# A change to a kernel

A Trainium2 kernel in raw Bass. Each change is traced through the code before it is run; then its result is given, and at the end why.

## The inputs

From the reference program:

~~~python
D_MODEL = 1024
BATCH = 1
SEQ = 512
DEPTH = 2
DEC_BATCH = 8
DEC_SEQ = 8
PAST_LEN = 1024
PAGE_SIZE = 128
N_AB = (DEPTH + 1) // 2
N_C = DEPTH // 2
HA = 4
DVA = D_MODEL // (2 * HA)
DQA = DVA // 2
HB = 4
DKB = D_MODEL // (2 * HB)
DVB = DKB
HC = 8
KVC = 2
DHC = D_MODEL // HC
HI = 8
DI = 64
HX = 4
DHX = D_MODEL // HX
N_MEM = 256
D_FF = 256 * ((8 * D_MODEL // 3 + 255) // 256)
CONV_W = 3
ROPE_THETA = 500000.0
ROT_DIV = 4
Q_BLOCK = 128
HGRN_CHUNK = 64
DSA_TOPK_MAX = 256
EPS = 1e-6
AB_SPLITS = (2 * HA * DQA, 2 * HA * DQA, HA * DVA, HB * DKB, HB * DKB, HB * DVB, HB * DVB)
C_SPLITS = (HC * DHC, KVC * DHC, KVC * DHC, HI * DI, DI, HI)
AB_WIDTH = sum(AB_SPLITS)
C_WIDTH = sum(C_SPLITS)
kernel_name = 'hybrid_diffattn_hgrn2_dsa_decode_step'
~~~

The reference program's inputs, by name, type and shape:

~~~text
x_prompt: float32 [1, 512, 1024]
x_sample: float32 [8, 8, 1024]
cache_diff_k: float32 [1, 80, 128, 4, 128]
cache_diff_v: float32 [1, 80, 128, 4, 128]
state_hgrn: float32 [1, 8, 4, 128, 128]
cache_dsa_k: float32 [1, 80, 128, 2, 128]
cache_dsa_v: float32 [1, 80, 128, 2, 128]
cache_dsa_ik: float32 [1, 80, 128, 64]
cache_mem_k: float32 [2, 8, 256, 4, 256]
cache_mem_v: float32 [2, 8, 256, 4, 256]
state_ffn_conv: float32 [2, 8, 2, 2816]
page_table: int32 [8, 8]
mem_prompt: float32 [1, 256, 1024]
norm_mix: float32 [2, 1024]
w_in_ab: float32 [1, 1024, 3584]
diff_lq1: float32 [1, 64]
diff_lk1: float32 [1, 64]
diff_lq2: float32 [1, 64]
diff_lk2: float32 [1, 64]
diff_subln: float32 [1, 128]
hgrn_lb_logits: float32 [2, 512]
hgrn_onorm: float32 [1, 128]
w_out_ab: float32 [1, 1024, 1024]
w_in_c: float32 [1, 1024, 2120]
idx_k_norm: float32 [1, 64]
w_out_c: float32 [1, 1024, 1024]
norm_x: float32 [2, 1024]
norm_mem: float32 [2, 1024]
w_xq: float32 [2, 1024, 1024]
w_xk: float32 [2, 1024, 1024]
w_xv: float32 [2, 1024, 1024]
w_xo: float32 [2, 1024, 1024]
norm_ffn: float32 [2, 1024]
w_ffn_in: float32 [2, 1024, 5632]
conv_ffn_w: float32 [2, 3, 2816]
conv_ffn_b: float32 [2, 2816]
w_ffn_out: float32 [2, 2816, 1024]
norm_final: float32 [1024]
~~~

## The kernel

This version passes the check below. Parts that the changes do not touch are left out, as marked.

~~~python
import math
import numpy as np
import concourse.bass as bass
from concourse import mybir
from contextlib import ExitStack
D = 1024
SEQ = 512
NB, TS = 8, 8
NSAMP = NB * TS
TOK = SEQ + NSAMP
NTILE = 5
PAST, PAGE = 1024, 128
# ... lines 13 to 16 left out
KC = D // 128
FC = DFF // 128
NMEM = 256
EPS = 1e-6
# ... lines 21 to 23 left out
COLS = [(i * 128, 128) for i in range(4)] + [(SEQ, NSAMP)]
# ... lines 25 to 37 left out
        at, n = CONST[name]
# ... lines 39 to 81 left out
        self.who = []
    def add(self, w):
        self.who.append(w)
        return len(self.who) - 1
# ... lines 86 to 94 left out
        return sum(1 for x in self.who[:n] if x)
    def count(self, w, n):
        return sum(1 for x in self.who[:n] if x == w)
class Chain:
    def __init__(self, eng, sem):
        self.eng, self.sem, self.n = eng, sem, 0
# ... lines 101 to 104 left out
def build(nc, A, O):
    f32, bf16, u8, i32, f32r = (mybir.dt.float32, mybir.dt.bfloat16, mybir.dt.uint8, mybir.dt.int32, mybir.dt.float32r)
    ALU, ACT, AX = mybir.AluOpType, mybir.ActivationFunctionType, mybir.AxisListType
    NW, NV, NC_ = 5, 3, 3
    NBANK = 6
    AW = 16640
    ctx = ExitStack()
    with ctx:
# ... lines 113 to 124 left out
        def two(name, shape):
            with nc.sbuf_tensor(name, shape, f32) as plain:
# ... lines 127 to 133 left out
        C = sb("C", [128, NC_, 2048])
        arena, arena_r = two("arena", [128, AW])
        spare, spare_r = two("spare", [128, 3072])
        gains = sb("gains", [128, 8, 10])
# ... lines 138 to 144 left out
        def const(name, rows=128):
# ... lines 146 to 177 left out
        oflat = oT[:, :, :].rearrange("p c t -> p (c t)")
        hflat = hT[:, :, :].rearrange("p c t -> p (c t)")
        xflat = xr[:, :, :].rearrange("p c t -> p (c t)")
        def chunks(*parts):
            at = [(v, c) for v in parts for c in range(v.shape[1])]
            return lambda k: at[k][0][:, at[k][1], :]
        hX = chunks(hH[:, :, :]), chunks(xL[:, :, :])
        def plain(v):
            return v.bitcast(f32)
        junk = oflat[:, 0:1024]
        ss, ms, sd, rstd = (stat[:, 8 * i:8 * i + 5] for i in range(4))
# ... lines 189 to 193 left out
        hsd, hrs = misc[:, 16:21], misc[:, 24:29]
        mem_ss, mem_ms, mem_sd, mem_rs = (misc[:, 32 + 2 * i:34 + 2 * i] for i in range(4))
# ... lines 196 to 202 left out
        L = {
# ... lines 204 to 220 left out
            "gu": oflat[:, 4 * TOK:8 * TOK].rearrange("p (e c t) -> p e c t", e=2, c=2),
            "gs": gs_t[:, :].rearrange("p (b w) -> p b w", b=8), "conv_out": oflat[:, 0:DFF],
# ... lines 223 to 233 stand in the diff
            "sels": region(12160 + 576, 288).bitcast(bf16), "expb": region(12160 + 1120, 256).bitcast(bf16),
# ... lines 235 to 250 stand in the diff
        oL_ab, oL_x, oL_c = low(12032, KC), low(3328, KC), (low(7424, 4), low(14048, 4))
        oX_ab, oX_x = (chunks(oH[:, :, :]), chunks(oL_ab)), (chunks(oH[:, :, :]), chunks(oL_x))
# ... lines 253 to 263 stand in the diff
        x_in = [sem(f"x_in{i}") for i in range(NTILE)]
# ... lines 265 to 267 left out
        rows_in = sem("rows_in")
        w_full = [sem(f"w_full{i}") for i in range(NW)]
        hi_done = sem("hi_done")
        lo_pool = sem("lo_pool")
        lo_done = sem("lo_done")
        w_free = sem("w_free")
# ... lines 274 to 277 left out
        proj_act = sem("proj_act")
        proj_dve = sem("proj_dve")
        tr_done = sem("tr_done")
        tr_act = sem("tr_act")
        tr_dve = sem("tr_dve")
        squares = sem("squares")
        means = sem("means")
        roots = sem("roots")
        rstds = sem("rstds")
# ... lines 287 to 302 left out
        stores = sem("stores")
        kv_in = sem("kv_in")
        swapped = sem("swapped")
        handoff = {k: sem(k) for k in ("lam_in", "lam_e", "decay_d", "decay_e", "qk_ready", "qk_used", "f_ready", "logf",
                                       "relu_done", "relu_used", "isc_done", "silu_done", "prod_done", "act_hi", "rest_done", "h_hi", "o_raw", "o_hi",
                                       "sq_done", "onorm_mean", "onorm_root", "onorm_rs",
                                       "onorm_done", "gate_done", "wz_ready", "kd_ready",
                                       "mem_sq", "mem_mean", "mem_root", "mem_rstd", "isc_out", "lists", "q_ready", "qz_ready")}
        def halves(w, cols, nk=KC):
# ... lines 312 to 314 left out
        def slot_view(t, ring, n):
            _, _, nk, cols = stream[n]
            width = sum(z - a for a, z in cols)
            return t[:, n % ring, 0:nk * width].rearrange("p (k c) -> p k c", c=width)
        blk = lambda a, b, step=512: [[(i, min(i + step, b))] for i in range(a, b, step)]
        HALF = ((0, FH), (FH, FC))
        ORDER = {}
        stream = []
        def add(name, w, blocks, nk=KC):
# ... lines 324 to 340 stand in the diff
                                                       for j in range(a, z)])
                add(f"down{l}{part}", A["w_ffn_out"][l][a * 128:z * 128, :], blk(0, D, 256), z - a)
# ... lines 343 to 351 left out
        CL = []
# ... lines 353 to 370 left out
        LOADS, at = [], 0
# ... lines 372 to 385 left out
        def rest(name, *names):
            nonlocal at
            at -= NW
            mark = len(LOADS)
            weights(name, *names)
            del LOADS[mark:mark + NW]
        def ffn(l):
# ... lines 393 to 399 stand in the diff
        rest("c_qkv", "xk1", "xv1")
# ... lines 401 to 408 left out
        assert sorted(n for kind, n in LOADS if kind == "w") == list(range(len(stream)))
# ... lines 410 to 431 left out
        def _(sp):
# ... lines 433 to 446 left out
            for kind, n in LOADS:
                if kind == "w":
                    load_weights(n)
                    continue
# ... lines 451 to 463 stand in the diff
                for n in range(a, z):
                    pool.wait_ge(hi_done, n + 1)
                    nc.gpsimd.tensor_tensor(slot_view(WL, NW, n), slot_view(W, NW, n), plain(slot_view(WH, NV, n)),
                                            ALU.subtract).then_inc(lo_pool, 1)
            def swap_lists():
                pool.wait_ge(handoff["lists"], 1)
# ... lines 470 to 478 stand in the diff
            pool.wait_ge(pages_in, 16)
            first_kc = next(n for n, (kind, _, _) in enumerate(CL) if kind == "kc")
            first_ik = next(n for n, (kind, _, _) in enumerate(CL) if kind == "ik")
            def add_squares(name):
                _, sq, acc = NORMS[name]
                for b in range(1, 4):
                    k = NORM_AT[name] * 3 + b
                    pool.wait_ge(x_sq, 4 * NORM_AT[name] + b + 1)
                    if b > 1:
                        pool.wait_ge(sq_added, k - 1)
# ... lines 489 to 500 stand in the diff
            spread_queries(1)
# ... lines 502 to 504 left out
        def _(pe):
            S = {"w": 0, "c": 0, "job": 0, "phase": 0, "xn": 0, "release": 0}
            pj, tj = Turns(), Turns()
            mm, tp = nc.tensor.matmul, nc.tensor.transpose
            def barrier():
                S["phase"] += 1
                pe.drain().then_inc(phase["pe"], 1)
                for e in ("act", "dve"):
                    pe.wait_ge(phase[e], S["phase"])
# ... lines 514 to 520 left out
            def open_tr(who):
                n = tj.add(who)
                if n >= 2:
                    w = tj.who[n - 2]
                    pe.wait_ge(tr_act if w == "A" else tr_dve, tj.count(w, n - 1))
                return tbank(n)
# ... lines 527 to 538 left out
            def slots_of(b):
                for s, (_, k0, nk, _) in enumerate(b):
                    n = S["w"]
                    S["w"] += 1
                    split_ready(pe, n)
                    yield slot_view(WH, NV, n), slot_view(WL, NW, n), k0, nk, s == 0, s == len(b) - 1
# ... lines 545 to 609 left out
            def turn_keys(mk):
                for g in range(4):
                    tr_unit("A", [((2 * c + m) * 128, mk[:, m, (2 * g + c) * 128:(2 * g + c + 1) * 128])
                                  for c in range(2) for m in range(2)])
            def turn_rows(src, tiles):
                for i in tiles:
                    for e in range(2):
                        tr_unit("D", [(c * 128, src[:, i, (4 * e + c) * 128:(4 * e + c + 1) * 128]) for c in range(4)])
# ... lines 618 to 730 left out
            def as_values(b, s):
                for half in range(2):
# ... lines 733 to 737 left out
                    if half == 0:
                        pe.drain().then_inc(c_free, 1)
# ... lines 740 to 743 left out
                S["release"] = 1
# ... lines 745 to 755 stand in the diff
                    if i == 4 and h > 4:
                        continue
                    u = open_bank("D")
                    for e in range(H):
                        lhs = (HK if h == 0 else QKs[n % 2])[:, e, c0:c0 + rows]
                        rhs = (HQ if h == 0 else QKs[n % 2])[:, e, c0:c0 + rows]
# ... lines 762 to 767 stand in the diff
                tr_unit("A", [(e * 128, QK[:, e, c0:c0 + rows]) for e in range(H)])
# ... lines 769 to 799 left out
            for c in range(KC):
# ... lines 801 to 805 left out
                mm(s[:, 512:576], const("ones"), L["sq"][:, c % 2, 512:576], start=True, stop=True).then_inc(handoff["onorm_mean"], 1)
            barrier()
            project_features("ab_out", oX_ab, "D")
            def cross_and_ffn(l, before):
# ... lines 810 to 830 stand in the diff
# ... lines 831 to 875 left out
                def xs_values(j, s):
                    for b in range(NB):
# ... lines 878 to 885 left out
                        if b < NB - 1:
# ... lines 887 to 894 stand in the diff
                project_features(f"xo{l}", oX_x, "D")
                def gate_columns(at):
# ... lines 897 to 899 left out
                    pe.wait_ge(rows_in, ROWS[f"ffn{l}"])
# ... lines 901 to 923 left out
            def tr_unit2(who, c):
# ... lines 925 to 927 left out
                ins.then_inc(tr_done, 1)
            cross_and_ffn(0, "ab_out")
            ready = normed("down01")
            def norm_and_memory(at, k0):
                if (at, k0) == (0, 4):
# ... lines 933 to 939 stand in the diff
# ... lines 940 to 963 left out
            for p in range(NB // 2):
# ... lines 965 to 982 left out
# ... lines 983 to 990 stand in the diff
# ... lines 991 to 1061 left out
        def _(act):
# ... lines 1063 to 1067 left out
            def ahead(k):
                while S["split"] < min(k, len(stream)):
                    n = S["split"]
                    S["split"] += 1
                    act.wait_ge(w_full[n % NW], w_target(n))
                    if n >= NV:
                        act.wait_ge(w_free, n - NV + 1)
                    fn(slot_view(WH, NV, n), slot_view(W, NW, n), ACT.Copy).then_inc(hi_done, 1)
            def blocks(name):
                for b in ORDER[name]:
                    ahead(S["slot"] + len(b) + 2)
                    S["slot"] += len(b)
                    yield b
                ahead(S["slot"] + 3)
            def barrier(stored=True):
                if S["stores"] and stored:
                    act.wait_ge(stores, 16 * S["stores"])
                S["phase"] += 1
                act.drain().then_inc(phase["act"], 1)
                for e in ("pe", "dve"):
                    act.wait_ge(phase[e], S["phase"])
            def store(dst, src):
                S["stores"] += 1
                act.dma_start(dst, src).then_inc(stores, 16)
            def load(dst, src):
                act.dma_start(dst, src).then_inc(rows_in, 16)
# ... lines 1094 to 1101 left out
            def tr(who):
                n = tj.add(who)
                if who != "A":
                    return None
                act.wait_ge(tr_done, n + 1)
                return tbank(n)
# ... lines 1108 to 1137 left out
            def roots_by_token():
                t = tr("A")
                fn(hsd[:, 0:4], t[:, 0:8:2], ACT.Sqrt, bias=eps_col, scale=1 / 8)
                fn(hsd[0:64, 4:5], t[0:64, 8:9], ACT.Sqrt, bias=eps_col[0:64], scale=1 / 8).then_inc(tr_act, 1)
            def squares_of(src, tiles, scratch, sums=ss, done=squares):
                for i, (c0, rows) in enumerate(tiles):
                    ins = fn(scratch[0:rows, :], src[0:rows, i, :], ACT.Square, accum_out=sums[0:rows, i:i + 1])
                    if i < len(tiles) - 1:
# ... lines 1146 to 1151 stand in the diff
            def take_roots():
                S["means"] += 1
                act.wait_ge(means, S["means"])
                fn(sd, ms, ACT.Sqrt).then_inc(roots, 1)
            def copies(name, tiles, dst, scale, before=None, after=None):
                for b, ((a, z), _) in enumerate(zip(dst, blocks(name), strict=True)):
                    if before:
                        before(b)
                    for i, (c0, rows) in enumerate(tiles):
                        for v in banks("A", 1):
                            fn(a(i)[0:rows], v[0:rows, 0:z], ACT.Copy, scale=scale[0:rows, i:i + 1]).then_inc(proj_act, 1)
                    if after:
                        after(b)
# ... lines 1165 to 1256 left out
            def past_outs(j):
                tr("D")
                tr_copy("A", PT[:, 4:8, :], view=lambda t: t.rearrange("p (c q) -> p c q", c=4))
# ... lines 1260 to 1272 stand in the diff
                load(L["S0"][:, g], A["state_hgrn"][0, g].rearrange("h k v -> k h v"))
# ... lines 1274 to 1286 stand in the diff
            for i, (c0, rows) in enumerate(COLS):
# ... lines 1288 to 1308 left out
            def high(c):
                act.wait_ge(handoff["o_raw"], c + 1)
                fn(oH[:, c, :], xr[:, c, :], ACT.Copy).then_inc(handoff["o_hi"], 1)
            square(0)
            square(1)
            for c in range(KC):
# ... lines 1315 to 1318 left out
                if c % 4 == 3:
                    act.wait_ge(handoff["onorm_root"], c + 1)
                    four = xr[:, c - 3:c + 1, :]
                    fn(four, four, ACT.Exp, scale=-0.5).then_inc(handoff["onorm_rs"], 1)
# ... lines 1323 to 1366 stand in the diff
                    for h in range(H):
                        ins = fn(p[:, h * 256:h * 256 + 256], s[:, h * 256:h * 256 + 256], ACT.Exp, bias=nms[n][:, h:h + 1],
                                 scale=256 ** -0.5, accum_out=sms[n][:, h:h + 1])
# ... lines 1370 to 1409 left out
                for part, (a, z) in enumerate(HALF):
                    pj.align(3)
                    for j, _ in enumerate(blocks(f"up{l}{part}")):
# ... lines 1413 to 1425 left out
                        if j == 0 and part == 1:
                            act.wait_ge(w_free, w_down0[l])
                        fn(aH[:, j, :], sil[:, k % 2], ACT.Copy).then_inc(handoff["act_hi"], 1)
                    residual(f"down{l}{part}", conv_rows if part else None)
            def turn_back(half):
                for i, (c0, rows) in enumerate(COLS):
# ... lines 1432 to 1457 stand in the diff
                if i < NTILE - 1:
# ... lines 1459 to 1462 left out
            act.wait_ge(means, S["means"])
            fn(sd, ms, ACT.Sqrt).then_inc(roots, 1)
# ... lines 1465 to 1498 left out
            for b, _ in enumerate(blocks("c_qkv")):
                for i, (c0, rows) in enumerate(COLS):
                    for v in banks("A", 1):
                        r = hrs[0:rows, i:i + 1]
                        if b < 2:
                            fn(L["c_tm"][0:rows, i, 512 * b:512 * b + 512], v[0:rows], ACT.Copy, scale=r).then_inc(proj_act, 1)
# ... lines 1505 to 1519 stand in the diff
            store(O["dsa_k_s"].rearrange("b t h d -> (b t) (h d)"), L["c_tm"][0:64, 4, 1024:1280])
# ... lines 1521 to 1532 left out
            def cs_prep(p):
                for bb in range(2):
                    for g in range(2):
                        tr("D")
# ... lines 1537 to 1544 stand in the diff
            roots_by_token()
# ... lines 1546 to 1556 left out
        def _(dve):
            S = {"phase": 0, "job": 0, "norms": 0, "rstds": 0}
            pj, tj = Turns(), Turns()
# ... lines 1560 to 1562 left out
            def ahead(k):
# ... lines 1564 to 1570 stand in the diff
            def blocks(name):
                for b in ORDER[name]:
                    ahead(S["slot"] + len(b) + 2)
                    S["slot"] += len(b)
                    yield b
                ahead(S["slot"] + 3)
            def pass_by(name, units, between=None):
                for b, _ in enumerate(blocks(name)):
                    for i in range(units):
                        pj.add("A")
                    if b == 0 and between:
                        between()
            def barrier():
                S["phase"] += 1
                dve.drain().then_inc(phase["dve"], 1)
                for e in ("pe", "act"):
                    dve.wait_ge(phase[e], S["phase"])
# ... lines 1588 to 1595 left out
            def tr(who):
                n = tj.add(who)
                if who != "D":
                    return None
                dve.wait_ge(tr_done, n + 1)
                return tbank(n)
# ... lines 1602 to 1610 left out
            def norm(width=D):
                mean_squares(width)
                S["rstds"] += 1
                v_.reciprocal(rstd, sd).then_inc(rstds, 1)
# ... lines 1615 to 1620 left out
            def rstd_over_features():
                tr("A"), tr("A")
                dve.wait_ge(tr_act, tj.count("A", len(tj.who)))
                step(v_.reciprocal(rs[:, :], rs[:, :]))
            def rstd_by_token():
# ... lines 1626 to 1631 stand in the diff
                    both = xT[:, 2 * b:2 * b + 2, :]
                    v_.tensor_tensor(both, both, pair(), ALU.add).then_inc(proj_dve, 3)
                    if name in NORMS:
                        g = NORMS[name][0]
                        for c in (2 * b, 2 * b + 1):
                            gain = gains[:, c, g:g + 1]
# ... lines 1638 to 1795 left out
            def os_copy(dst):
                return lambda j, s: v_.tensor_copy(dst, s[:, 0:128]).then_inc(out_copied, 1)
            def as_turned(b):
                o = tr("D")[:, 0:128].rearrange("p (h m q) -> p h q m", h=H, m=4)[:, :, :, 0:2]
                v_.tensor_reduce(out=oT[:, 0:H, SEQ + 8 * b:SEQ + 8 * b + 8], in_=o, axis=AX.X, op=ALU.add).then_inc(tr_dve, 1)
            attend(NB, one_max(64 ** -0.5), as_normal, past_outs, os_copy(OSa), as_prep, turned=as_turned)
            barrier()
# ... lines 1803 to 1810 stand in the diff
# ... lines 1811 to 1846 left out
            for n in range(1, len(LEVELS)):
# ... lines 1848 to 1854 left out
                v_.tensor_tensor(q[:, :, :, 0:h], q[:, :, :, 0:h], cut(HK)[:, :, :, 0:h], ALU.mult)\
# ... lines 1856 to 1861 stand in the diff
                ins = v_.tensor_tensor(cut(QK), cut(B)[:, :, :, w - 1:w].to_broadcast([128, H, n, w]), cut(B), ALU.subtract)
# ... lines 1863 to 1918 left out
# ... lines 1919 to 1960 stand in the diff
# ... lines 1961 to 2048 left out
                    residual(f"down{l}{part}", conv_rows if part else None)
# ... lines 2050 to 2068 stand in the diff
            dve.wait_ge(rstds, S["rstds"])
            for i, (c0, rows) in enumerate(COLS):
                k = L["i_tm"][0:rows, i, 512:576]
                step(v_.scalar_tensor_tensor(out=k, in0=k, scalar=rstd[0:rows, i:i + 1], in1=L["ikn"][0:rows, :],
                                             op0=ALU.mult, op1=ALU.mult))
# ... lines 2074 to 2076 left out
                v_.tensor_copy(L["ikd"][0:rows, i], k.unsqueeze(1).to_broadcast([rows, 2, 64]))
            v_.tensor_copy(L["iqd"][0:64], L["i_tm"][0:64, 4, 0:512].rearrange("p (h d) -> p h d", h=8).unsqueeze(2)
                           .to_broadcast([64, 8, 2, 64]))
# ... lines 2080 to 2257 left out
    arrays, A, O = {}, {}, {}
# ... lines 2259 to 2261 left out
        A[name] = nc.dram_tensor(f"in_{name}", a.shape, mybir.dt.from_np(a.dtype), kind="ExternalInput").ap()
    for name, a in zip(("consts", "levels"), constants()):
        arrays[f"in_{name}"] = a
        A[name] = nc.dram_tensor(f"in_{name}", a.shape, mybir.dt.from_np(a.dtype), kind="ExternalInput").ap()
# ... lines 2266 to 2269 left out
        elif name in ("y_p", "diff_k_s", "diff_v_s", "hgrn_s", "dsa_k_s", "dsa_v_s", "dsa_ik_s"):
            ap = ap[0]
        elif name in ("mem_k", "mem_v", "conv_p"):
            ap = ap[:, 0]
        O[name] = ap
# ... lines 2275 to 2277 left out
~~~

## The check

Each version is built for the chip and then run in the instruction-level simulator with its race detector on. The run must end, and the outputs must be finite and agree with the reference within bounds. A version can fail by a data race, a semaphore race, a deadlock, NaN or inf, wrong values, a read of memory that it has not written, or a refusal by the build. The simulator fills memory that was never written with NaN and refuses most reads of bytes that still belong to an earlier tile.

## Change 1, to the kernel above

~~~diff
--- before.py
+++ after.py
@@ -223,11 +223,10 @@
             "i_tm": region(0, 5, 584), "iwT": region(2920, 64), "wz": region(2984, 320), "ikn": region(3560, 64),
             "ikj": region(3624, 64), "ikT": region(3688, TOK), "relup": region(4264, 2, 512), "IKT": region(5288, 2, 1024),
             "relu": region(7336, 2, 1088), "iqs": region(9512, 4, 64), "ropet_i": region(10024, 2, 256), "iqT": oT[:, 0:4, :],
-            "iqd": region(12160, 8, 2, 64), "ikd": region(13184, 5, 2, 64), "mem1": region(7336, 2, 1024), "junk1": region(5288, 1024),
+            "iqd": region(12160, 8, 2, 64), "ikd": region(13184, 5, 2, 64),
             "iscp": [region(14048, 256), region(14304, 384), region(14688, 512)], "iscs": region(15200, 576),
             "work": region(0, 576), "eq": region(576, 576), "rank": region(1152, 576), "top": region(16288, 8),
             "cnt": region(16296, 8), "tops": region(1728, 256), "tops_other": region(1984, 256), "pairs": region(2240, 257),
-            "kv_out": oflat[:, 0:2048].rearrange("p (m d) -> p m d", m=2),
             "c_tm": region(3328, 5, 1280), "v_c": region(9728, 5, 256), "kT_c": region(11008, 2, TOK), "qT_c": hT[:, :, :],
             "qs_c": region(13536, 8, 2, 32), "KT_c": region(3328, 4, 1024), "ropet_c": region(0, 2, 320),
             "selp": [region(12160 + a, n).bitcast(bf16) for a, n in ((0, 128), (128, 192), (320, 256))],
@@ -235,16 +234,20 @@
             "yT": xr[:, :, :], "y": [hflat[:, D * i:D * i + D] for i in range(4)] + [oflat[:, 3072:3072 + D]],
         }
         aH, aL = (arena_r[:, at:at + FH * TOK].rearrange("p (c t) -> p c t", t=TOK) for at in (0, FH * TOK))
-        mH, mR = (v[:, at:at + KC * NMEM].rearrange("p (c t) -> p c t", t=NMEM)
-                  for v, at in ((arena_r, 12032), (arena, 12032 + KC * NMEM)))
-        mL = arena_r[:, 12032 + KC * NMEM:12032 + 2 * KC * NMEM].rearrange("p (c t) -> p c t", t=NMEM)
-        mX = chunks(mH), chunks(mL)
         def by_chunk(v, n):
             return v.rearrange("p (c t) -> p c t", c=n)
-        m1H = by_chunk(spare_r[:, 0:2048], 8)
-        m1L = by_chunk(spare_r[:, 2048:3072], 4), by_chunk(arena_r[:, 11008:12032], 4)
-        m1R = by_chunk(spare[:, 2048:3072], 4), by_chunk(arena[:, 11008:12032], 4)
-        m1X = chunks(m1H), chunks(*m1L)
+        MEM_AT = (15360, 11008)
+        memH = by_chunk(spare_r[:, 0:2048], 8)
+        memL, memR = ([(by_chunk(v[:, 2048:3072], 4), by_chunk(w[:, at:at + 1024], 4)) for at in MEM_AT]
+                      for v, w in ((spare_r, arena_r), (spare, arena)))
+        memX = [(chunks(memH), chunks(*lo)) for lo in memL]
+        def mem_piece(t, u):
+            return t[u % 2][:, :, u // 2 * 128:u // 2 * 128 + 128]
+        def mem_high(u):
+            return memH[:, 4 * (u % 2):4 * (u % 2) + 4, u // 2 * 128:u // 2 * 128 + 128]
+        MEM_ROWS = region(4608, 2, 1024), region(7336, 2, 1024)
+        MEM_JUNK = region(6656, 1024), region(5288, 1024)
+        KV_OUT = [v.rearrange("p (m d) -> p m d", m=2) for v in (xflat[:, 2560:4608], oflat[:, 0:2048])]
         aX = chunks(aH), chunks(aL)
         def low(at, n):
             return arena_r[:, at:at + n * TOK].rearrange("p (c t) -> p c t", t=TOK)
@@ -253,11 +256,11 @@
         oX_c = chunks(oH[:, :, :]), chunks(*oL_c)
         def two_chunks(at):
             return region(at, 2, TOK)
-        NORMS = {"ab_out": (2, 7936, 9088), "xo0": (6, 7936, 9088), "down01": (1, 5760, 12672),
+        NORMS = {"ab_out": (2, 5120, 6272), "xo0": (6, 7936, 9088), "down01": (1, 5760, 12672),
                  "c_out": (3, 5120, 6272), "xo1": (7, 7936, 9088), "down11": (8, 5760, 12672)}
         NORM_AT = {name: n for n, name in enumerate(NORMS)}
         FIRST = 16 * 9
-        ROWS = {"hgrn": 128, "mem0": 144, "ffn0": 192, "ikn": 224, "mem1": 224, "ffn1": 272}
+        ROWS = {"mem0": 16, "hgrn": 144, "ffn0": 192, "ikn": 224, "mem1": 224, "ffn1": 272}
         JOBS_AP = [(i, h) for i in range(4) for h in range(H)]
         JOBS_CP = [(i, hp) for i in range(4) for hp in range(4)]
         first_in = sem("first_in")
@@ -324,17 +327,16 @@
             ORDER[name] = [halves(w, cols, nk) for cols in blocks]
             for b in ORDER[name]:
                 stream.extend(b)
+        def add_memory(l):
+            add(f"xk{l}", A["w_xk"][l], blk(0, D))
+            add(f"xv{l}", A["w_xv"][l], blk(0, D))
         add("a_in", A["w_in_ab"][0], blk(0, 1536))
         add("b_gates", A["w_in_ab"][0], blk(1536, 2560, 256) + blk(3072, 3584, 256))
         add("b_values", A["w_in_ab"][0], blk(2560, 3072))
+        add_memory(0)
         add("ab_out", A["w_out_ab"][0], blk(0, D, 256))
-        def add_memory(l):
-            add(f"xk{l}", A["w_xk"][l], blk(0, D))
-            add(f"xv{l}", A["w_xv"][l], blk(0, D))
         def add_rest(l):
             add(f"xq{l}", A["w_xq"][l], blk(0, D, 256))
-            if l == 0:
-                add_memory(l)
             add(f"xo{l}", A["w_xo"][l], blk(0, D, 256))
             for part, (a, z) in enumerate(HALF):
                 add(f"up{l}{part}", A["w_ffn_in"][l], [[(128 * j, 128 * j + 128), (DFF + 128 * j, DFF + 128 * j + 128)]
@@ -393,7 +395,7 @@
             return [f"up{l}0", f"down{l}0", f"up{l}1", f"down{l}1"]
         weights("a_in")
         caches(diff_slots)
-        rest("b_gates", "b_values", "ab_out", "xq0", "xk0", "xv0")
+        rest("b_gates", "b_values", "xk0", "xv0", "ab_out", "xq0")
         caches(cross_slots, 0)
         rest("xo0", *ffn(0), "c_idx")
         caches(lambda: CL.extend([("ik", p, 0) for p in range(NB // 2)]))
@@ -451,13 +453,15 @@
                 if n == 0:
                     sp.wait_ge(pages_in, 16)
                 load_cache(sp, n, 0)
-        POOL0 = next(n for n, e in enumerate(stream) if e is ORDER["c_qkv"][0][0]) + NV
-        POOL1 = POOL0 + sum(len(b) for name in ("c_qkv", "xk1", "xv1") for b in ORDER[name]) - NV
+        at_slot = lambda name: next(n for n, e in enumerate(stream) if e is ORDER[name][0][0])
+        POOL_RUNS = (at_slot("xk0"), at_slot("ab_out")), (at_slot("c_qkv") + NV, at_slot("c_out"))
+        POOL_SLOTS = [n for a, z in POOL_RUNS for n in range(a, z)]
         def split_ready(eng, n):
-            if POOL0 <= n < POOL1:
-                eng.wait_ge(lo_pool, n - POOL0 + 1)
+            pooled = sum(1 for m in POOL_SLOTS if m <= n)
+            if n in POOL_SLOTS:
+                eng.wait_ge(lo_pool, pooled)
             else:
-                eng.wait_ge(lo_done, n + 1 - (POOL1 - POOL0 if n >= POOL1 else 0))
+                eng.wait_ge(lo_done, n + 1 - pooled)
         @block.gpsimd
         def _(pool):
             def rests(a, z):
@@ -470,9 +474,9 @@
                 for e in range(2):
                     pool.dma_start(L["tops_other"][64 * e:64 * e + 64], L["tops"][64 - 64 * e:128 - 64 * e]).then_inc(swapped, 16)
             def spread_queries(l):
-                pool.wait_ge(handoff["q_ready"], l)
+                pool.wait_ge(handoff["q_ready"], l + 1)
                 nc.gpsimd.memset(L["qzx"], 0.0).then_inc(handoff["qz_ready"], 1)
-                pool.wait_ge(handoff["qz_ready"], 2 * l - 1)
+                pool.wait_ge(handoff["qz_ready"], 2 * l + 1)
                 nc.gpsimd.tensor_copy(L["qzx"].rearrange("p c (b w) -> p c b w", w=72)[:, :, :, 0:8],
                                       L["qxT"][:, :, SEQ:TOK].rearrange("p c (b t) -> p c b t", b=NB))\
                     .then_inc(handoff["qz_ready"], 1)
@@ -489,12 +493,16 @@
                     nc.gpsimd.tensor_tensor(two_chunks(acc), two_chunks(acc), two_chunks(sq), ALU.add).then_inc(sq_added, 1)
             for n, (kind, _, _) in enumerate(CL):
                 if n == first_ik:
-                    for name in ("ab_out", "xo0", "down01"):
+                    rests(*POOL_RUNS[0])
+                    add_squares("ab_out")
+                    spread_queries(0)
+                    for name in ("xo0", "down01"):
                         add_squares(name)
                 if n == first_kc + NC_:
-                    rests(POOL0, POOL1 - 8)
+                    a, z = POOL_RUNS[1]
+                    rests(a, z - 8)
                     swap_lists()
-                    rests(POOL1 - 8, POOL1)
+                    rests(z - 8, z)
                 if kind[0] != "m":
                     load_cache(pool, n, 1)
             add_squares("c_out")
@@ -745,11 +753,33 @@
                 return ins
             attend(list(range(NB)), as_prep, as_scores, past_units, as_values, turned=[[(0, OSa)]])
             barrier()
-            project_features("b_gates", hX, "D")
+            def memory0(at):
+                if at == 2:
+                    pe.wait_ge(rows_in, ROWS["mem0"])
+                    turn_rows(MEM_ROWS[0], range(2))
+            project_features("b_gates", hX, "D", between=memory0)
             project("b_values", hX, COLS, "A")
             barrier()
             QKs = [L["QK"], L["QK2"]]
             HQ, HK, QK, ATT, KD, SS, ib = L["HQ"], L["HK"], L["QK"], L["ATT"], L["KD"], L["SS"], L["ib"]
+            def memory_slots():
+                xh, xl = memX[0]
+                for name in ("xk0", "xv0"):
+                    for b in ORDER[name]:
+                        banks = []
+                        for wh, wl, k0, nk, first, last in slots_of(b):
+                            for u, (c0, rows) in enumerate(COLS[0:2]):
+                                if first:
+                                    banks.append(open_tr("A"))
+                                for k in range(nk):
+                                    for e, (v, w) in enumerate(((xh, wh), (xh, wl), (xl, wh))):
+                                        ins = mm(banks[u], v(k0 + k)[:, c0:c0 + rows], w[:, k, :],
+                                                 start=first and k == 0 and e == 0, stop=last and k == nk - 1 and e == 2)
+                                if last:
+                                    ins.then_inc(tr_done, 1)
+                            pe.drain().then_inc(w_free, 1)
+                            yield
+            memory = memory_slots()
             for n, h in enumerate(LEVELS):
                 pe.wait_ge(handoff["qk_ready"], n + 1)
                 for i, (c0, rows) in enumerate(COLS):
@@ -762,6 +792,9 @@
                         ins = mm(bank(u)[0:rows, e * 128:e * 128 + rows], lhs, rhs, start=True, stop=True)
                     ins.then_inc(proj_done, 1)
                 pe.drain().then_inc(handoff["qk_used"], 1)
+                next(memory)
+                next(memory)
+            assert next(memory, None) is None
             barrier()
             pe.wait_ge(handoff["qk_ready"], len(LEVELS) + 1)
             for i, (c0, rows) in enumerate(COLS):
@@ -810,21 +843,11 @@
                 def memory(at):
                     if at == 1:
                         mean_over_features(before)
-                    if l == 0 and at == 1:
-                        pe.wait_ge(rows_in, ROWS["mem0"])
-                    if l == 0 and at >= 2:
-                        turn_rows(L["mem"], [at - 2])
-                    if l == 1 and at == 2:
-                        pe.wait_ge(kv_in, 32)
+                    if at == 2:
+                        pe.wait_ge(kv_in, 32 * l + 32)
                         turn_keys(L["mem"])
                 project_features(f"xq{l}", hX, "D", normed(before), memory)
                 barrier()
-                if l == 0:
-                    project("xk0", mX, COLS[0:2], "A")
-                    project("xv0", mX, COLS[0:2], "A")
-                    barrier()
-                    turn_keys(L["mk"])
-                    barrier()
                 qT, mkT, mv, qz = L["qxT"], L["mkT"], L["mv"], L["qzx"]
                 KTs = [L["mkK"], L["mkT"]]
                 def xp_scores(i, s):
@@ -887,8 +910,7 @@
                             ins.then_inc(c_free, 1)
                     S["release"] = 1
                     return ins
-                if l == 1:
-                    pe.wait_ge(handoff["qz_ready"], 2)
+                pe.wait_ge(handoff["qz_ready"], 2 * l + 2)
                 attend([0], None, xs_scores, xs_units, xs_values,
                        turned=[[(128 * n, OSx[:, 128 * n:128 * n + 128]) for n in range(4)]])
                 barrier()
@@ -933,7 +955,7 @@
                     mean_by_token("down01")
                 if (at, k0) == (1, 0):
                     pe.wait_ge(rows_in, ROWS["mem1"])
-                    turn_rows(L["mem1"], range(2))
+                    turn_rows(MEM_ROWS[1], range(2))
             project("c_idx", hX, COLS, "A", lambda u, k: ready(k), norm_and_memory)
             barrier()
             iT, ikT = L["iqT"], L["ikT"]
@@ -983,8 +1005,8 @@
                 ins.then_inc(handoff["relu_used"], 1)
             pe.wait_ge(handoff["isc_out"], 1)
             project("c_qkv", hX, COLS, "A")
-            project("xk1", m1X, COLS[0:2], "A")
-            project("xv1", m1X, COLS[0:2], "A")
+            project("xk1", memX[1], COLS[0:2], "A")
+            project("xv1", memX[1], COLS[0:2], "A")
             barrier()
             for i, (c0, rows) in enumerate(COLS):
                 for g in range(2):
@@ -1146,6 +1168,21 @@
                         step(ins)
                     else:
                         ins.then_inc(done, 1)
+            def memory_rows(l):
+                act.wait_ge(rows_in, ROWS[f"mem{l}"])
+                squares_of(MEM_ROWS[l], COLS[0:2], MEM_JUNK[l], mem_ss, handoff["mem_sq"])
+                first = len(tj.who)
+                for u in range(4):
+                    tr("D")
+                    act.wait_ge(tr_dve, tj.count("D", first + u + 1))
+                    fn(mem_high(u), mem_piece(memR[l], u), ACT.Copy).then_inc(handoff["h_hi"], 1)
+                act.wait_ge(handoff["mem_mean"], l + 1)
+                fn(mem_sd, mem_ms, ACT.Sqrt).then_inc(handoff["mem_root"], 1)
+            def fetch_memory(l):
+                for dst, name in ((L["mem"], "mem_k"), (L["mv"], "mem_v")):
+                    act.dma_start(dst, O[name][l].rearrange("(m p) h d -> p m (h d)", p=128)).then_inc(kv_in, 16)
+            def memory_store(l, name):
+                store(O[f"mem_{name}"][l].rearrange("(m p) h d -> p m (h d)", p=128), KV_OUT[l])
             def turn_keys():
                 for g in range(4):
                     tr_copy("A", L["mkT"][:, 2 * g:2 * g + 2, :], view=lambda t: t.rearrange("p (c m) -> p c m", c=2))
@@ -1260,13 +1297,16 @@
                 tr("D")
             attend(NB, one_exp(64 ** -0.5), past_outs, as_prep, turned=1)
             barrier()
+            load(MEM_ROWS[0], A["mem_prompt"][0].rearrange("(m p) d -> p m d", p=128))
             HQ, HK = L["HQ"], L["HK"]
             pj.align(3)
             dsts = [(dst[:, 2 * g:2 * g + 2], f) for dst, f in ((HQ, ACT.Silu), (HK, ACT.Sigmoid), (oT[:, 4:8, :], ACT.Silu))
                     for g in range(2)]
-            for (dst, f), _ in zip(dsts, blocks("b_gates"), strict=True):
+            for b, ((dst, f), _) in enumerate(zip(dsts, blocks("b_gates"), strict=True)):
                 added_block()
                 fn(dst, dst, f)
+                if b == 1:
+                    memory_rows(0)
             copies("b_values", COLS, [((lambda i: L["ib"][:, i, :]), 512)], hrs)
             barrier()
             for g in range(8):
@@ -1274,13 +1314,31 @@
             QKs = [L["QK"], L["QK2"]]
             act.wait_ge(handoff["f_ready"], 1)
             fn(L["QK"], L["B"], ACT.Ln).then_inc(handoff["logf"], 1)
+            first = S["slot"]
+            def keys_and_values(j):
+                name, b = "kkvv"[j], j % 2
+                if j == 0:
+                    act.wait_ge(handoff["mem_rstd"], 1)
+                if j == 2:
+                    act.wait_ge(stores, 16 * S["stores"])
+                for i in range(2):
+                    fn(KV_OUT[0][:, i, 512 * b:512 * b + 512], tr("A"), ACT.Copy, scale=mem_rs[:, i:i + 1]).then_inc(tr_act, 1)
+                if b == 1:
+                    act.wait_ge(tr_act, tj.count("A", len(tj.who)))
+                    memory_store(0, name)
             for n, h in enumerate(LEVELS):
                 if h:
                     act.wait_ge(handoff["decay_d"], n)
                     e = QKs[n % 2] if h <= 4 else QKs[n % 2][:, :, 0:SEQ]
                     fn(e, e, ACT.Exp).then_inc(handoff["decay_e"], 1)
+                ahead(min(first + 2 * n + 3, first + 16))
+                if n in (3, 5, 7):
+                    keys_and_values((n - 3) // 2)
                 for i in range(5 if h <= 4 else 4):
                     pj.add("D")
+            keys_and_values(3)
+            S["slot"] += 16
+            ahead(S["slot"] + 3)
             barrier()
             act.wait_ge(handoff["decay_d"], len(LEVELS))
             fn(L["QK"], L["QK"], ACT.Exp).then_inc(handoff["decay_e"], 1)
@@ -1323,44 +1381,18 @@
             for c in range(KC):
                 high(c)
             barrier()
-            load(L["mem"], A["mem_prompt"][0].rearrange("(m p) d -> p m d", p=128))
+            fetch_memory(0)
             residual("ab_out")
             def cross_and_ffn(l):
-                def high(u):
-                    e, c0 = u % 2, u // 2 * 128
-                    act.wait_ge(tr_dve, tj.count("D", S["mem"] + u + 1))
-                    fn(mH[:, 4 * e:4 * e + 4, c0:c0 + 128], mR[:, 4 * e:4 * e + 4, c0:c0 + 128], ACT.Copy).then_inc(handoff["h_hi"], 1)
                 pj.align(3)
                 for g, _ in enumerate(blocks(f"xq{l}")):
                     for _ in range(3):
                         pj.add("D")
                     if g == 0:
                         roots_over_features()
-                    if l == 1:
-                        if g == 1:
-                            turn_keys()
-                        continue
-                    if g == 0:
-                        act.wait_ge(rows_in, ROWS["mem0"])
-                        act.wait_ge(proj_dve, pj.count("D", len(pj.who)))
-                        squares_of(L["mem"], COLS[0:2], junk)
-                        S["mem"] = len(tj.who)
-                    elif g < 3:
-                        tr("D"), tr("D")
-                        high(2 * g - 2)
-                        high(2 * g - 1)
-                    else:
-                        take_roots()
+                    if g == 1:
+                        turn_keys()
                 barrier()
-                if l == 0:
-                    act.wait_ge(rstds, S["means"] - 1)
-                    for name, dst in (("xk0", L["mk"]), ("xv0", L["mv"])):
-                        copies(name, COLS[0:2], [((lambda i, b=b: dst[:, i, 512 * b:512 * b + 512]), 512) for b in range(2)], rstd)
-                    barrier()
-                    store(O["mem_k"][l].rearrange("(m p) h d -> p m (h d)", p=128), L["mk"])
-                    store(O["mem_v"][l].rearrange("(m p) h d -> p m (h d)", p=128), L["mv"])
-                    turn_keys()
-                    barrier(stored=False)
                 def xp_exps(j, n, s, p):
                     if j == 2:
                         act.wait_ge(stores, 16 * S["stores"])
@@ -1432,26 +1464,13 @@
                     tr_copy("A" if i % 2 else "D", L["y"][i][0:rows, 512 * half:512 * half + 512], view=lambda t: t[0:rows, :])
             cross_and_ffn(0)
             load(L["ikn"], A["idx_k_norm"].to_broadcast([128, 64]))
-            load(L["mem1"], A["mem_prompt"][0].rearrange("(m p) d -> p m d", p=128))
+            load(MEM_ROWS[1], A["mem_prompt"][0].rearrange("(m p) d -> p m d", p=128))
             def rows_rooted(b):
                 if b == 0:
                     roots_by_token()
                     act.wait_ge(hrs_ready, 2)
-            def memory_high(b):
-                if b > 0:
-                    return
-                act.wait_ge(rows_in, ROWS["mem1"])
-                squares_of(L["mem1"], COLS[0:2], L["junk1"], mem_ss, handoff["mem_sq"])
-                first = len(tj.who)
-                for u in range(4):
-                    tr("D")
-                    act.wait_ge(tr_dve, tj.count("D", first + u + 1))
-                    fn(m1H[:, 4 * (u % 2):4 * (u % 2) + 4, u // 2 * 128:u // 2 * 128 + 128],
-                       m1R[u % 2][:, :, u // 2 * 128:u // 2 * 128 + 128], ACT.Copy).then_inc(handoff["h_hi"], 1)
-                act.wait_ge(handoff["mem_mean"], 1)
-                fn(mem_sd, mem_ms, ACT.Sqrt).then_inc(handoff["mem_root"], 1)
             copies("c_idx", COLS, [((lambda i: L["i_tm"][:, i, 0:512]), 512), ((lambda i: L["i_tm"][:, i, 512:584]), 72)],
-                   hrs, rows_rooted, memory_high)
+                   hrs, rows_rooted, lambda b: memory_rows(1) if b == 0 else None)
             act.wait_ge(proj_act, pj.count("A", len(pj.who)))
             for i, (c0, rows) in enumerate(COLS):
                 ins = fn(L["ikj"][0:rows, :], L["i_tm"][0:rows, i, 512:576], ACT.Square, accum_out=ss[0:rows, i:i + 1])
@@ -1505,15 +1524,14 @@
                         else:
                             step(fn(L["c_tm"][0:rows, i, 1024:1280], v[0:rows, 0:256], ACT.Copy, scale=r))
                             fn(L["v_c"][0:rows, i, :], v[0:rows, 256:512], ACT.Copy, scale=r).then_inc(proj_act, 1)
-            act.wait_ge(handoff["mem_rstd"], 1)
-            out = [((lambda i, b=b: L["kv_out"][:, i, 512 * b:512 * b + 512]), 512) for b in range(2)]
-            copies("xk1", COLS[0:2], out, mem_rs)
-            act.wait_ge(proj_act, pj.count("A", len(pj.who)))
-            store(O["mem_k"][1].rearrange("(m p) h d -> p m (h d)", p=128), L["kv_out"])
-            act.wait_ge(stores, 16 * S["stores"])
-            copies("xv1", COLS[0:2], out, mem_rs)
-            act.wait_ge(proj_act, pj.count("A", len(pj.who)))
-            store(O["mem_v"][1].rearrange("(m p) h d -> p m (h d)", p=128), L["kv_out"])
+            out = [((lambda i, b=b: KV_OUT[1][:, i, 512 * b:512 * b + 512]), 512) for b in range(2)]
+            act.wait_ge(handoff["mem_rstd"], 2)
+            for name in "kv":
+                if name == "v":
+                    act.wait_ge(stores, 16 * S["stores"])
+                copies(f"x{name}1", COLS[0:2], out, mem_rs)
+                act.wait_ge(proj_act, pj.count("A", len(pj.who)))
+                memory_store(1, name)
             barrier()
             store(O["dsa_k_p"].rearrange("(i p) h d -> p i (h d)", p=128), L["c_tm"][:, 0:4, 1024:1280])
             store(O["dsa_v_p"].rearrange("(i p) h d -> p i (h d)", p=128), L["v_c"][:, 0:4, :])
@@ -1537,8 +1555,7 @@
                         tr_copy("A", L["KT_c"][:, 2 * bb + g, 512:1024])
             attend(NB // 2, one_exp(128 ** -0.5), past_outs, cs_prep, turned=1)
             barrier()
-            for dst, src in ((L["mem"], O["mem_k"][1]), (L["mv"], O["mem_v"][1])):
-                act.dma_start(dst, src.rearrange("(m p) h d -> p m (h d)", p=128)).then_inc(kv_in, 16)
+            fetch_memory(1)
             residual("c_out")
             cross_and_ffn(1)
             turn_back(1)
@@ -1564,7 +1581,7 @@
                 while S["split"] < min(k, len(stream)):
                     n = S["split"]
                     S["split"] += 1
-                    if POOL0 <= n < POOL1:
+                    if n in POOL_SLOTS:
                         continue
                     dve.wait_ge(hi_done, n + 1)
                     v_.tensor_tensor(slot_view(WL, NW, n), slot_view(W, NW, n), plain(slot_view(WH, NV, n)), ALU.subtract).then_inc(lo_done, 1)
@@ -1626,6 +1643,19 @@
                 tr("A")
                 dve.wait_ge(tr_act, tj.count("A", len(tj.who)))
                 v_.reciprocal(hrs, hsd).then_inc(hrs_ready, 1)
+            def memory_rows(l):
+                for u in range(4):
+                    gain = gains[:, 4 * (u % 2):4 * (u % 2) + 4, 4 + l:5 + l].to_broadcast([128, 4, 128])
+                    v_.tensor_tensor(mem_piece(memR[l], u), tr("D").rearrange("p (c t) -> p c t", c=4), gain, ALU.mult)\
+                        .then_inc(tr_dve, 1)
+                for u in range(4):
+                    S["hi"] += 1
+                    dve.wait_ge(handoff["h_hi"], S["hi"])
+                    v_.tensor_tensor(mem_piece(memL[l], u), mem_piece(memR[l], u), plain(mem_high(u)), ALU.subtract)
+                dve.wait_ge(handoff["mem_sq"], l + 1)
+                v_.tensor_scalar(mem_ms, mem_ss, 1.0 / D, EPS, ALU.mult, ALU.add).then_inc(handoff["mem_mean"], 1)
+                dve.wait_ge(handoff["mem_root"], l + 1)
+                v_.reciprocal(mem_rs, mem_sd).then_inc(handoff["mem_rstd"], 1)
             def residual(name, after=None):
                 pj.align(3)
                 for b, _ in enumerate(blocks(name)):
@@ -1803,8 +1833,10 @@
             HQ, HK, QK, B, ATT, SS = (L[k] for k in ("HQ", "HK", "QK", "B", "ATT", "SS"))
             pj.align(3)
             dsts = [dst[:, 2 * g:2 * g + 2] for dst in (HQ, HK, oT[:, 4:8, :]) for g in range(2)]
-            for dst, _ in zip(dsts, blocks("b_gates"), strict=True):
+            for b, (dst, _) in enumerate(zip(dsts, blocks("b_gates"), strict=True)):
                 v_.tensor_tensor(dst, pair(), over_features(), ALU.mult).then_inc(proj_dve, 3)
+                if b == 1:
+                    memory_rows(0)
             pass_by("b_values", 5)
             barrier()
             for e in range(H):
@@ -1856,6 +1888,9 @@
                     .then_inc(handoff["qk_ready"], 1)
                 attend_level(n - 1, LEVELS[n - 1])
             attend_level(len(LEVELS) - 1, LEVELS[-1])
+            for _ in range(8):
+                tr("A")
+            S["slot"] += 16
             barrier()
             for w, n, a in ((128, 4, 0), (TS, NB, SEQ)):
                 cut = lambda t: t[:, :, a:a + w * n].rearrange("p e (n s) -> p e n s", s=w)
@@ -1919,42 +1954,14 @@
             residual("ab_out")
             def cross_and_ffn(l):
                 pj.align(3)
-                piece = lambda t, u: t[:, 4 * (u % 2):4 * (u % 2) + 4, u // 2 * 128:u // 2 * 128 + 128]
-                def raw(u):
-                    gain = gains[:, 4 * (u % 2):4 * (u % 2) + 4, 4 + l:5 + l].to_broadcast([128, 4, 128])
-                    v_.tensor_tensor(piece(mR, u), tr("D").rearrange("p (c t) -> p c t", c=4), gain, ALU.mult).then_inc(tr_dve, 1)
-                def rest(u):
-                    S["hi"] += 1
-                    dve.wait_ge(handoff["h_hi"], S["hi"])
-                    v_.tensor_tensor(piece(mL, u), piece(mR, u), plain(piece(mH, u)), ALU.subtract)
                 for g, _ in enumerate(blocks(f"xq{l}")):
                     if g == 0:
                         rstd_over_features()
                     v_.tensor_tensor(L["qxT"][:, 2 * g:2 * g + 2], pair(), over_features(), ALU.mult).then_inc(proj_dve, 3)
-                    if l == 1:
-                        for _ in range(4 if g == 1 else 0):
-                            tr("A")
-                        continue
-                    for u in (2 * g - 4, 2 * g - 3) if g >= 2 else ():
-                        rest(u)
-                    for u in (2 * g - 2, 2 * g - 1) if 1 <= g <= 2 else ():
-                        raw(u)
-                    if g == 3:
-                        norm()
-                if l == 1:
-                    dve.drain().then_inc(handoff["q_ready"], 1)
+                    for _ in range(4 if g == 1 else 0):
+                        tr("A")
+                dve.drain().then_inc(handoff["q_ready"], 1)
                 barrier()
-                if l == 0:
-                    step(v_.memset(L["qzx"], 0.0))
-                    for c in range(KC):
-                        v_.tensor_copy(L["qzx"][:, c, :].rearrange("p (b w) -> p b w", w=72)[:, :, 0:8],
-                                       L["qxT"][:, c, SEQ:TOK].rearrange("p (b t) -> p b t", b=NB))
-                    pass_by("xk0", 2)
-                    pass_by("xv0", 2)
-                    barrier()
-                    for i in range(4):
-                        tr("A")
-                    barrier()
                 def xp_normal(j, n, p):
                     r = rss[n]
                     step(v_.reciprocal(r[:, 0:4], sms[n][:, 0:4]))
@@ -2050,19 +2057,7 @@
             cross_and_ffn(0)
             def norm_and_memory():
                 rstd_by_token()
-                piece = lambda t, u: t[:, :, u // 2 * 128:u // 2 * 128 + 128]
-                for u in range(4):
-                    gain = gains[:, 4 * (u % 2):4 * (u % 2) + 4, 5:6].to_broadcast([128, 4, 128])
-                    v_.tensor_tensor(piece(m1R[u % 2], u), tr("D").rearrange("p (c t) -> p c t", c=4), gain, ALU.mult).then_inc(tr_dve, 1)
-                for u in range(4):
-                    S["hi"] += 1
-                    dve.wait_ge(handoff["h_hi"], S["hi"])
-                    v_.tensor_tensor(piece(m1L[u % 2], u), piece(m1R[u % 2], u),
-                                     plain(m1H[:, 4 * (u % 2):4 * (u % 2) + 4, u // 2 * 128:u // 2 * 128 + 128]), ALU.subtract)
-                dve.wait_ge(handoff["mem_sq"], 1)
-                v_.tensor_scalar(mem_ms, mem_ss, 1.0 / D, EPS, ALU.mult, ALU.add).then_inc(handoff["mem_mean"], 1)
-                dve.wait_ge(handoff["mem_root"], 1)
-                v_.reciprocal(mem_rs, mem_sd).then_inc(handoff["mem_rstd"], 1)
+                memory_rows(1)
             pass_by("c_idx", 5, norm_and_memory)
             dve.wait_ge(rows_in, ROWS["ikn"])
             norm(64)
~~~

### Trace

1. Hunks in order.
- L: drops "mem1", "junk1", "kv_out".
- Views: `memH` (spare 0:2048), `memL/memR` (spare 2048:3072 plus arena 15360 or 11008), `MEM_ROWS`, `MEM_JUNK`, `KV_OUT[0]` = xflat 2560:4608.
- `NORMS["ab_out"]` to 5120/6272; `ROWS` mem0 16, hgrn 144.
- Stream and `rest`: xk0, xv0 before ab_out.
- `POOL_RUNS`, `split_ready`: `lo_pool`, `lo_done`.
- Pool: `q_ready`, `qz_ready` counts; new `rests`, `spread_queries(0)`.
- PE: `memory0`, `memory_slots` inside LEVELS; old layer-0 block removed; `kv_in`, `qz_ready`; `memX[1]`.
- ACT: `memory_rows`, `fetch_memory`, `memory_store`, `keys_and_values`; old blocks removed.
- DVE: `POOL_SLOTS`, `memory_rows`, eight `tr("A")`, `q_ready` in both layers.

2. Slot count. Each of xk0 and xv0 has two 512-column blocks. ACT and DVE add `S["slot"] += 16`, so four slots per block; the body of `halves` is left out. PE calls `next(memory)` twice per level, and the 16 slots need 16 such calls, so `len(LEVELS)` = 8. ACT's `n in (3, 5, 7)` fits that length. The three engines agree.

3. Does the slot pipeline deadlock in LEVELS? Call the first memory slot F. ACT enters with split at F+3, from the closing `ahead(S["slot"] + 3)` of b_values. At level n it runs `ahead(F+2n+3)`, splitting up to slot F+2n+2. That slot waits `w_free >= F+2n`, meaning slots up to F+2n-1 are freed, which PE does after level n-1.
- n=1: slots F+3, F+4 need F and F+1 freed; PE level 0 needs only splits F, F+1.
- n=7: capped at F+16, slot F+15 needs F+12 freed, done after PE level 6.
PE level n needs ACT's Exp n, issued before `ahead`, and slots F+2n, F+2n+1, split by ACT's level n-1. No cycle forms here.

4. Transposition turns, numbered from T. Block 0 (slots 0-3, PE levels 0-1) opens T, T+1; block 1 (levels 2-3) opens T+2, T+3; block 2 (levels 4-5) T+4, T+5; block 3 (levels 6-7) T+6, T+7. `open_tr` waits for the consumer of turn n-2. At PE level 4, T+4 needs T+2 or T consumed?
By the code it needs turn T+2. At PE level 2, T+2 needs turn T consumed, and ACT consumes T only in `keys_and_values(0)` at n=3. That call follows `act.wait_ge(handoff["decay_d"], 3)` and `ahead(F+9)`.

5. Following step 4. `ahead(F+9)` at n=3 splits F+7 and F+8; slot F+8 waits `w_free >= F+8-3+1 = F+6`, so slots F+4 and F+5 must be freed. PE processes F+4 and F+5 in the two `next(memory)` calls after level 2, if blocks hold four slots. Slot F+4 is the first of block 1 and runs `open_tr("A")` for T+2, waiting `tr_act` for turn T. ACT gives that only after `ahead(F+9)` returns. With two blocks of four slots per name the block boundaries fall at F+4, so this would be a cycle.

6. The slot count of step 2 needs rechecking, since step 5 rests on it. W holds `nk*width` per slot; the passing code has `rests(POOL1 - 8, POOL1)` and k0 values 0 and 4 (`(at, k0) == (0, 4)` in c_idx, whose first block is 512 wide). So a 512-column block has two slots, k0 = 0 and 4, of four chunks each, as the name `halves` says. Then xk0 and xv0 hold 2 names × 2 blocks × 2 slots = 8 slots, not 16, unless k0 also takes 2 and 6. The condition `(0, 4)` allows k0 in 0, 2, 4, 6 as well. Both readings must be followed.

7. Which reading do the printed lines support? `POOL1 - 8` in the passing code leaves 8 slots after `swap_lists`: all of xk1 and xv1 at two slots per block, or xv1 alone at four. SBUF budget per partition: arena 65 KiB, spare 12 KiB, C 24 KiB, and xT, oT, hT, xr at 8×576×4 = 18 KiB each, 72 KiB, total 173 KiB. The Trainium skill, "SBUF — State Buffer", gives about 208 KiB usable of 224 active. W, WL (NW=5 each) and WH (NV=3) make 13 slots. At 4×512×4 = 8 KiB per slot that is 104 KiB, impossible. At 2×512×4 = 4 KiB it is 52 KiB, total 225 KiB, already at the limit; aliasing among the left-out declarations (`two`, W against WL) must recover some. With WL aliasing W, 8 slots of 8 KiB still give 237 KiB; 8 slots of 4 KiB give 205 KiB, which fits. So slots are 1024 floats, four per 512 block, 16 in all. Step 2 stands and the assert holds.

8. Step 5 again with care. ACT splits by level: n=0 target F+3, nothing new; n=1 F+3, F+4; n=2 F+5, F+6 (F+6 needs `w_free >= F+4`: slots F..F+3, after PE level 1, reachable); n=3 F+7 needs `w_free >= F+5`, which means slot F+4 freed. The count convention is fixed by `act.wait_ge(w_free, n - NV + 1)`: slot n reuses the WH buffer of n-3, so the count n-2 means slots 0..n-3 freed. Slot F+7 shares WH with F+4.
PE on slot F+4: `first` is true, `banks.append(open_tr("A"))` adds turn T+2, and `pe.wait_ge(tr_act, tj.count("A", n - 1))` includes turn T, owned by "A". The `pe.drain().then_inc(w_free, 1)` for F+4 lies after that wait. ACT increments `tr_act` for T inside `keys_and_values(0)`, placed after `ahead(...)` at n=3. The wait precedes any increment that could meet it.

9. Could the generator phase shift this? The first `next` runs slot F and yields; after level n slots 2n and 2n+1 run. Sixteen calls cover 16 slots and the assert call ends the generator. Phase does not matter: the cycle is F+4 freed ← turn T consumed ← `ahead(F+9)` ← F+4 freed. Is `first` in ACT equal to F? `S["slot"]` has advanced over a_in, b_gates, b_values, and xk0 follows in the stream, so yes. Does an earlier `tr("A")` cover the count? `tr_act` rises once per consumed A turn; T is unconsumed, so the value stays one short. The helper `fn` and `tbank` are left out; `open_tr` and `ahead` are printed whole.

10. Earlier places, briefly. `memory_rows(0)`: four D turns on all three engines after block 1; `rows_in` 16 is the load after the barrier, and later loads come after b_values. `mem_sq`, `mem_mean`, `mem_root` use l+1. Whether arena 4608:7680 and 15360:16384 overlap HQ/HK or ib lies in left-out lines. Pool's `rests` waits `hi_done`; `lo_pool` counts continue across runs. `qz_ready` 1, 2, 3, 4 and `kv_in` 32, 64 match.

11. Weighing. The cycle of step 8 between PE's `open_tr` wait on `tr_act` and ACT's `w_free` wait for slot F+7 follows from printed lines on every schedule, given four slots per block. No earlier fault is shown. The forecast is a deadlock at HGRN level 2 to 3.

Verdict before the run: it deadlocks (chance of passing: 7 in 100).

### Result

The version deadlocked.

~~~text
DeadlockException: Deadlock detected!
simulate(): machine quiescent with 44 timeline(s) still parked — deadlock:
  core 0 I-1056: parked on SemWait { wait: SyncWait { sync_type: semaphore, id: 118, ant_name: Some("w_free"), wait_mode: sem_ge_imm, wait_value: Some(33), wait_reg: None }, receive_overhead_ns: 0 }
  core 0 I-21675: parked on SemWait { wait: SyncWait { sync_type: semaphore, id: 118, ant_name: Some("w_free"), wait_mode: sem_ge_imm, wait_value: Some(33), wait_reg: None }, receive_overhead_ns: 8 }
  core 0 I-24236: parked on SemWait { wait: SyncWait { sync_type: semaphore, id: 166, ant_name: Some("qk_used"), wait_mode: sem_ge_imm, wait_value: Some(4), wait_reg: None }, receive_overhead_ns: 7 }
  core 0 I-3964: parked on SemWait { wait: SyncWait { sync_type: semaphore, id: 115, ant_name: Some("hi_done"), wait_mode: sem_ge_imm, wait_value: Some(36), wait_reg: None }, receive_overhead_ns: 35 }
[cut]
~~~

## Trying a fix

Step 8 found this. With F = 28, `w_free` 33 is the wait for slot 35 (F+7), and `hi_done` 36 waits for its split; the printed list is cut before any `tr_act` line. ACT must consume turn T before `ahead` waits on slot F+4.

~~~diff
--- before.py
+++ after.py
@@ -1332,7 +1332,7 @@
                     e = QKs[n % 2] if h <= 4 else QKs[n % 2][:, :, 0:SEQ]
                     fn(e, e, ACT.Exp).then_inc(handoff["decay_e"], 1)
-                ahead(min(first + 2 * n + 3, first + 16))
                 if n in (3, 5, 7):
                     keys_and_values((n - 3) // 2)
+                ahead(min(first + 2 * n + 3, first + 16))
                 for i in range(5 if h <= 4 else 4):
                     pj.add("D")
~~~

At n = 3, 5, 7 the consumed block ended at PE level n-2, whose slots and Exp are already issued, so `keys_and_values` can finish. PE's next block then opens its banks and frees the slots `ahead` waits for; F+15 needs F+12, freed at level 6. Turn and slot counts stay equal. The remaining risk is a hidden second fault: `KV_OUT[0]`, `MEM_ROWS[0]` or `qzx` overlapping live data in left-out lines, or the order of cache loads. Chance of passing: 72 in 100.

The patched version passed the check.

The run confirms that consuming block j before `ahead` at n = 3, 5 and 7 removes the cycle, and that the overlaps or cache order feared in the forecast fail no check. The patched version was not run on a chip. The patch cures the fault by reordering two calls: no wait or barrier is added and no part of the change is given up, though the splits at those levels are now issued after the evacuation.

## Why change 1 failed

The rule comes from the code: a bank's consumer must not stand behind a wait that the bank's producer meets only after that bank is consumed. Before the change no transpose bank was handed over between PE and ACT inside the LEVELS loop, and no weight slots were split there. The waits are explicit semaphore waits in the code, so a chip would hang as well (not run).

The trace in hindsight. Step 8 decided it. Step 3 was false: "No cycle forms here" ignored `tr_act`, and the cycle stands at n=3. Step 3 was also wrong that ACT's level n-1 splits both F+2n and F+2n+1: that level stops at F+2n, and from n=1 on F+2n+1 is split at level n. Step 6's two slots per 512-column block was false, and step 7 corrected it to four; the parked wait value agrees with four. Steps 2, 6 and 7 rested on left-out lines: step 7's sum guessed "WL aliasing W" and tile sizes. Step 10's overlap doubt over arena 4608:7680 and 15360:16384 is settled for the checker, since the patched version keeps those lines; the chip was not run.

To carry over. When weight-slot prefetch and PSUM evacuation share one engine's loop in raw Bass, run the trip where the producer opens a new block and check that the evacuation it waits for is issued before any prefetch wait on that block's slot being freed.
